# A change to a kernel

A Trainium2 kernel in Tile for eight cores. Each change is traced through the code before it is run; then its result is given, and at the end why.

## The inputs

From the reference program:

~~~python
D_MODEL = 2048
BATCH = 1
SEQ = 256
DEPTH = 2
CHUNK = 64
EPS = 1e-6
N_EVEN = (DEPTH + 1) // 2
N_ODD = DEPTH // 2
GMLP_BLOCK = 128
A_HEADS = 8
A_HEAD_DIM = D_MODEL // 2 // A_HEADS
D_A = A_HEADS * A_HEAD_DIM
POOL_WINDOWS = (2, 4, 8, 16)
B_GROUPS = len(POOL_WINDOWS)
B_GROUP_DIM = D_MODEL // 2 // B_GROUPS
D_B = B_GROUPS * B_GROUP_DIM
C_HEADS = 16
Q_LORA = 512
KV_LORA = 512
NOPE_DIM = 128
ROPE_DIM = 64
V_DIM = 128
ROPE_THETA = 10000.0
Q_BLOCK = 128
D_FF = -(-8 * D_MODEL // (3 * 256)) * 256
kernel_name = "hybrid_gmlp_pool_mla_stream_trunk"
_drawn_inputs = setup_float32
def setup_float32(seed: int = 0) -> dict:
    key = jax.random.key(0)
    ks = jax.random.split(key, 24)
    f32 = jnp.float32
    def w(k, shape, fan_in):
        return jax.random.normal(k, shape, f32) * (fan_in ** -0.5)
    def gain(k, shape):
        return 1.0 + 0.05 * jax.random.normal(k, shape, f32)
    return {
        'x': jax.random.normal(ks[0], (BATCH, SEQ, D_MODEL), f32),
        'g_mix': gain(ks[1], (DEPTH, D_MODEL)),
        'g_ffn': gain(ks[2], (DEPTH, D_MODEL)),
        'g_final': gain(ks[3], (D_MODEL,)),
        'w_in_ab': w(ks[4], (N_EVEN, D_MODEL, 2 * D_A + D_B), D_MODEL),
        'g_v': gain(ks[5], (N_EVEN, D_A)),
        'w_s': w(ks[6], (N_EVEN, A_HEADS, GMLP_BLOCK, GMLP_BLOCK), GMLP_BLOCK),
        'b_s': 1.0 + 0.1 * jax.random.normal(ks[7], (N_EVEN, A_HEADS, GMLP_BLOCK), f32),
        'w_pool': w(ks[8], (N_EVEN, B_GROUPS, B_GROUP_DIM, B_GROUP_DIM), B_GROUP_DIM),
        'pool_scale': 1.0 + 0.1 * jax.random.normal(ks[9], (N_EVEN, D_B), f32),
        'w_out_ab': w(ks[10], (N_EVEN, D_A + D_B, D_MODEL), D_A + D_B),
        'w_in_c': w(ks[11], (N_ODD, D_MODEL, Q_LORA + KV_LORA + ROPE_DIM), D_MODEL),
        'g_cq': gain(ks[12], (N_ODD, Q_LORA)),
        'g_ckv': gain(ks[13], (N_ODD, KV_LORA)),
        'w_uq': w(ks[14], (N_ODD, Q_LORA, C_HEADS * (NOPE_DIM + ROPE_DIM)), Q_LORA),
        'w_ukv': w(ks[15], (N_ODD, KV_LORA, C_HEADS * (NOPE_DIM + V_DIM)), KV_LORA),
        'w_out_c': w(ks[16], (N_ODD, C_HEADS * V_DIM, D_MODEL), C_HEADS * V_DIM),
        'w_gate': w(ks[17], (DEPTH, D_MODEL, D_FF), D_MODEL),
        'w_up': w(ks[18], (DEPTH, D_MODEL, D_FF), D_MODEL),
        'w_down': w(ks[19], (DEPTH, D_FF, D_MODEL), D_FF),
    }
def setup_float32(seed=0):
    import zlib
    import numpy as np
    out = dict(_drawn_inputs(seed))
    spreads = {}
    factors = {'g_v': 3.106, 'g_cq': 8.0, 'g_ckv': 6.845}
    for name, (base, spread) in spreads.items():
        noise = np.random.default_rng([zlib.crc32(name.encode()), seed]).standard_normal(out[name].shape)
        drawn = base * np.exp(spread * noise) if base else spread * noise
        out[name] = __import__('jax').numpy.asarray(drawn.astype(out[name].dtype))
    for name, factor in factors.items():
        out[name] = (out[name] * factor).astype(out[name].dtype)
    return out
def setup_inputs():
    return {k: jnp.asarray(v).astype(jnp.bfloat16) for k, v in setup_float32(0).items()}
~~~

## The kernel

This version passes the check below. Parts that the changes do not touch are left out, as marked.

~~~python
import numpy as np
from contextlib import ExitStack
from concourse import mybir
import concourse.bass as bass
from concourse.libnrt import PhysicalAddress, get_dma_mask_from_physical, logical_to_physical_core_id
BF = mybir.dt.bfloat16
HF = mybir.dt.float16
F32 = mybir.dt.float32
ALU = mybir.AluOpType
ACTF = mybir.ActivationFunctionType
AX = mybir.AxisListType
BACKLOG = 2.6
NSEM = 37
A8 = ("core_a", "core_b", "hbm")
GROUPS = [list(range(8))]
EPS = 1e-6
WINDOWS = (2, 4, 8, 16)
def input_shard_spec():
    return {
        "g_ffn": (None, A8),
        "g_final": (A8,),
        "g_v": (None, A8),
# ... lines 23 to 34 left out
def band_table():
    t = np.arange(256)
    out = np.zeros((4, 128, 384), np.float16)
    for g, win in enumerate(WINDOWS):
        b = np.zeros((256, 256), np.float32)
        for tt in t:
            cnt = min(tt + 1, win)
            b[max(0, tt - win + 1):tt + 1, tt] = 1.0 / cnt
            b[tt, tt] -= 1.0
        out[g, :, 0:256] = b[0:128, :]
        out[g, :, 256:384] = b[128:256, 128:256]
    return out
def rope_table():
    pos = np.arange(256, dtype=np.float32)
    inv = (10000.0 ** (-np.arange(0, 64, 2, dtype=np.float32) / 64)).astype(np.float32)
    ang = inv[:, None] * pos[None, :]
    c, s = np.cos(ang), np.sin(ang)
    cos = np.concatenate([c, c, c, c], 0)
    sin = np.concatenate([-s, s, -s, s], 0)
    key = np.stack([np.concatenate([c, c], 0).T.reshape(2, 128, 64), np.concatenate([-s, s], 0).T.reshape(2, 128, 64)], 2)
    key = key.transpose(1, 0, 2, 3).reshape(128, 256)
    return np.concatenate([cos, sin, key], 1).astype(np.float32)
def kernel(tc, ins, outs):
    nc = tc.nc
    out = outs[0]
    ET = mybir.EngineType
    es = ExitStack()
    with es:
        W = es.enter_context(tc.sbuf_pool(name="w", bufs=1))
        C = es.enter_context(tc.sbuf_pool(name="c", bufs=1))
        T = es.enter_context(tc.sbuf_pool(name="t", bufs=2))
        P = es.enter_context(tc.psum_pool(name="p", bufs=1))
        es.enter_context(tc.manual_schedule(engines={ET.PE, ET.SP, ET.Pool, ET.DVE, ET.Activation}))
        band_d = nc.inline_tensor(band_table().reshape(4 * 128, 384), name="bandtab")
        rope_d = nc.inline_tensor(rope_table(), name="ropetab")
        eye_d = nc.inline_tensor(np.eye(128, dtype=np.float32), name="eyetab")
        def gup(nm, dt=F32):
            return P.tile([128, 512 if dt == F32 else 1024], dt, name=nm, tag="gu", bufs=6)
        def sm(nm, dt=F32):
            return P.tile([128, 512 if dt == F32 else 1024], dt, name=nm, tag="sm", bufs=2)
        SYNC = mybir.DependencyInfo(mybir.DependencyClass.Sync, mybir.DependencyReason.DATA)
        queue = []
        def ld(o, i, cost, limit=BACKLOG, after=None):
            d = nc.sync.dma_start(out=o, in_=i)
            if after is not None:
                tc.add_manual_dep(d.ins, after.ins.name, SYNC)
            queue.append((d, cost))
            total = 0.0
            for prev, c in reversed(queue):
                total += c
                if total > limit:
                    if prev is not d:
                        tc.add_manual_dep(d.ins, prev.ins.name, SYNC)
                    break
            return d
        w8 = W.tile([128, 16, 256], BF, name="xinw", tag="w_oc")
        xin = w8[:].rearrange("p k n -> p (k n)").rearrange("p (b f) -> p b f", b=2)
        eye = C.tile([128, 128], F32, name="eye")
        eyeb = C.tile([128, 128], BF, name="eyeb")
        gm = C.tile([16, 128], BF, name="gm")
        gr = C.tile([16, 128], BF, name="gr")
        gf = C.tile([128, 32], F32, name="gf")
        nc.sync.dma_start(out=eye[:], in_=eye_d[:, :])
        nc.scalar.dma_start(out=gm[:], in_=ins["g_mix"][0].rearrange("(j p) -> j p", p=128))
        ld(xin[:, 0, :], ins["x"][0, 0:128, :], 1.45, 99)
        nc.scalar.dma_start(out=xin[:, 1, :], in_=ins["x"][0, 128:256, :])
        pid = nc.sync.partition_id()
        G_MIX1, G_FFN, G_V, G_POOL, G_C = 16, 18, 22, 23, 24
        s1 = W.tile([128, 24 * 512], BF, name="s1", tag="s1")
        w_in = s1[:, 0:8192].rearrange("p (k n) -> p k n", k=16)
        w_oab = s1[:, 8192:12288].rearrange("p (k n) -> p k n", k=16)
        winab = ins["w_in_ab"][0].rearrange("(k p) n -> p k n", p=128)
        for kk in range(0, 16, 8):
            ld(w_in[:, kk:kk + 8, 256:384], winab[:, kk:kk + 8, bass.ds(1024 + pid * 128, 128)], 1.46, 99)
        ws_in = C.tile([128, 128], BF, name="ws_in")
        nc.sync.dma_start(out=ws_in[:], in_=ins["w_s"][0, 0])
        for kk in range(0, 16, 8):
            ld(w_in[:, kk:kk + 8, 384:512], winab[:, kk:kk + 8, bass.ds(pid * 128, 128)], 1.46, 5.0)
        for kk in range(0, 16, 4):
            ld(w_in[:, kk:kk + 4, 0:256], winab[:, kk:kk + 4, bass.ds(2048 + (pid // 2) * 256, 256)], 0.8, 5.0)
        nc.sync.dma_start(out=gr[0:2, :], in_=ins["g_mix"][1, bass.ds(pid * 256, 256)].rearrange("(j p) -> j p", p=128))
        nc.sync.dma_start(out=gr[2:6, :], in_=ins["g_ffn"][:, :].rearrange("l (j p) -> (l j) p", p=128))
        nc.sync.dma_start(out=gr[6:7, :], in_=ins["g_v"][:, :])
        nc.sync.dma_start(out=gr[7:8, :], in_=ins["pool_scale"][:, :])
        nc.sync.dma_start(out=gr[8:12, :], in_=ins["g_cq"][0].rearrange("(k p) -> k p", p=128))
        nc.sync.dma_start(out=gr[12:16, :], in_=ins["g_ckv"][0].rearrange("(k p) -> k p", p=128))
        bsb = C.tile([128, 128], BF, name="bsb")
        nc.sync.dma_start(out=bsb[:], in_=ins["b_s"][0, 0:1, :].to_broadcast([128, 128]))
        band = C.tile([128, 384], HF, name="band")
        nc.sync.dma_start(out=band[:], in_=band_d[bass.ds((pid // 2) * 128, 128), :])
        wp = C.tile([128, 2, 128], BF, name="wp")
        nc.sync.dma_start(out=wp[:], in_=ins["w_pool"][0, 0].rearrange("(k p) n -> p k n", p=128))
        xown = C.tile([128, 2, 256], BF, name="xown")
        ld(xown[:], ins["x"][0, :, bass.ds(pid * 256, 256)].rearrange("(b p) f -> p b f", p=128), 0.3)
        oab4 = ins["w_out_ab"][0].rearrange("(k p) n -> p k n", p=128)
        for kk in (0, 4, 8, 12):
            ld(w_oab[:, kk:kk + 4, :], oab4[:, kk:kk + 4, :], 0.8)
        def load_gu(layer, after=None):
            wg = W.tile([128, 16, 704], BF, name=f"wg{layer}", tag="wg")
            wu = W.tile([128, 16, 704], BF, name=f"wu{layer}", tag="wu")
            g4 = ins["w_gate"][layer].rearrange("(k p) n -> p k n", p=128)
            u4 = ins["w_up"][layer].rearrange("(k p) n -> p k n", p=128)
            for kt in range(16):
                limit = 2.2 if layer == 1 and kt < 7 else BACKLOG
                ld(wg[:, kt, :], g4[:, kt, :], 0.55, limit, after=after if kt == 3 else None)
                ld(wu[:, kt, :], u4[:, kt, :], 0.55, limit)
            return wg, wu
        def load_wd(layer, wd):
            src = ins["w_down"][layer].rearrange("(r f) n -> r f n", r=8)
            def tail():
                for r in range(8):
                    ld(wd[16 * r:16 * r + 16, 0:4, :], src[r, 640:704, :].rearrange("(p q) n -> p q n", q=4), 0.1)
            tail()
            for i in range(5):
                for h in range(2):
                    ld(wd[:, 4 + 8 * i + 4 * h:8 + 8 * i + 4 * h, :], src[4 * h:4 * h + 4, 128 * i:128 * i + 128, :].rearrange("r p n -> p r n"), 0.8)
        wg0, wu0 = load_gu(0)
        wd0 = W.tile([128, 44, 256], BF, name="wd0")
        load_wd(0, wd0)
        w_c = W.tile([128, 16, 128], BF, name="w_c")
        w_kr = W.tile([128, 16, 64], BF, name="w_kr")
        winc = ins["w_in_c"][0].rearrange("(k p) n -> p k n", p=128)
        for kk in range(0, 16, 4):
            ld(w_c[:, kk:kk + 4, :], winc[:, kk:kk + 4, bass.ds(pid * 128, 128)], 0.75)
            ld(w_kr[:, kk:kk + 4, :], winc[:, kk:kk + 4, 1024:1088], 0.4)
        w_uq = W.tile([128, 4, 384], BF, name="w_uq")
        for kk in range(0, 4, 2):
            ld(w_uq[:, kk:kk + 2, :], ins["w_uq"][0].rearrange("(k p) n -> p k n", p=128)[:, kk:kk + 2, :], 0.6)
        w_ukv = W.tile([128, 4, 512], BF, name="w_ukv")
        for kk in range(0, 4, 2):
            ld(w_ukv[:, kk:kk + 2, :], ins["w_ukv"][0].rearrange("(k p) n -> p k n", p=128)[:, kk:kk + 2, :], 0.8)
        zero = C.tile([128, 256], BF, name="zero")
        nc.vector.memset(zero[:], 0.0)
        wcount = [0]
        def warm(n):
            wcount[0] += 1
            pw = sm(f"warm{wcount[0]}")
            for i in range(n):
                nc.tensor.matmul(pw[:, 0:256], zero[:, 0:128], zero[:], start=i == 0, stop=i == n - 1, skip_group_check=True)
        warm(16)
        nc.scalar.preload_act_table(ACTF.Sqrt)
        nc.vector.tensor_copy(eyeb[:], eye[:])
        pgr = sm("pgr", BF)
        nc.tensor.transpose(pgr[:, 0:16], gm[:], eyeb[0:16, 0:16])
        nc.vector.tensor_copy(gf[:, 0:16], pgr[:, 0:16])
        epst = C.tile([128, 1], F32, name="epst")
        nc.gpsimd.memset(epst[:], EPS)
        onesf = C.tile([128, 128], F32, name="onesf")
        nc.gpsimd.memset(onesf[:], 1.0)
        onesb = C.tile([128, 128], BF, name="onesb")
        nc.gpsimd.memset(onesb[:], 1.0)
        onesD = C.tile([128, 1], F32, name="onesD")
        nc.gpsimd.memset(onesD[:], 1.0 / 2048)
        SM2 = 192.0
        indc = C.tile([128, 2], F32, name="indc")
        nc.gpsimd.memset(indc[:], 0.0)
        nc.gpsimd.memset(indc[0:8, 1:2], 1.0 / 512)
        nc.gpsimd.memset(indc[0:4, 1:2], 0.0)
        nc.gpsimd.memset(indc[0:4, 0:1], SM2 / 512)
        indk = C.tile([128, 128], F32, name="indk")
        nc.gpsimd.memset(indk[:], 0.0)
        nc.gpsimd.memset(indk[0:8, :], 1.0 / 512)
        nc.gpsimd.memset(indk[0:4, :], 0.0)
        indx = C.tile([128, 130], F32, name="indx")
        nc.gpsimd.memset(indx[:], EPS / 2048)
        nc.gpsimd.memset(indx[:, 0:1], EPS * SM2 / 2048)
        eps2 = C.tile([128, 1], F32, name="eps2")
        nc.gpsimd.memset(eps2[:], EPS * EPS)
        epsq = C.tile([128, 2], F32, name="epsq")
        nc.gpsimd.memset(epsq[:], 0.0)
        nc.gpsimd.memset(epsq[:, 0:1], EPS * EPS * (SM2 - 1) / 128)
        negt = C.tile([128, 64], BF, name="negt")
        nc.gpsimd.memset(negt[:], 0.0)
        nc.gpsimd.memset(negt[0:1, :], -1.0e30)
        indm = C.tile([128, 128], BF, name="indm")
        nc.gpsimd.memset(indm[:], 0.0)
        nc.gpsimd.memset(indm[0:1, 0:64], 1.0)
        stats = []
        for i in range(2):
            st = C.tile([128, 2, 128], F32, name=f"stat{i}")
            nc.gpsimd.memset(st[:], 0.0)
            stats.append(st)
        stats = [stats[i % 2] for i in range(5)]
        qr = C.tile([128, 256], HF, name="qr")
        xa = [C.tile([128, 16, 128], HF, name=f"xa{b}") for b in range(2)]
        xb = [C.tile([128, 16, 128], HF, name=f"xb{b}", tag=f"xb{b}") for b in range(2)]
        act = [[C.tile([128, 8, 2, 128], HF, name=f"act{b}{i}") for i in range(2)] for b in range(2)]
        act4 = C.tile([128, 8, 256], HF, name="act4")
        at = C.tile([128, 4, 256], HF, name="at_tail")
        a8 = act[0][0][:].rearrange("p r j t -> p r (j t)")
        y8 = act[0][1][:].rearrange("p r j t -> p r (j t)")
        ob8 = act[1]
        cbuf = [act4[:, :, b * 128:b * 128 + 128] for b in range(2)]
        vst = C.tile([128, 8, 2], F32, name="vst")
        fst = [C.tile([128, 8, 1], F32, name=f"fst{b}") for b in range(2)]
        BK = lambda b: slice(b * 128, b * 128 + 128)
        cur = {}
        def open_cc(n, shared):
            cm = tc.collective(replica_groups=GROUPS, shared_outs=shared, sems=n)
            cur["cm"] = cm
            cur["cc"] = cm.__enter__()
            cur["i"] = 0
        def close_cc():
            cur["cm"].__exit__(None, None, None)
        def ag(dst, src, pat="R p f -> S p R f", **kw):
            cc = cur["cc"]
            s = cc.sems[cur["i"]]
            cur["i"] += 1
            n = cc.remote_dma_broadcast_einops(dst, src, remote_sem=s, repeat=pat, **kw)
            cc.wait_inc(s, n, acquire=[dst])
        STAT = "R p f -> S (R p) f"
        def send_points(pairs):
            cc = cur["cc"]
            sems = [cc.sems[cur["i"] + n] for n in range(len(pairs))]
            cur["i"] += len(pairs)
            for arm in tc.SwitchCoreId([ET.Pool], n=128):
                rank = arm.logical % 8
                base = arm.logical - rank
                engines, peers = 0xffff, []
                for r in range(8):
                    ph = logical_to_physical_core_id(base + r)
                    engines &= get_dma_mask_from_physical(arm.pa.phys, ph)
                    peers.append(PhysicalAddress.from_phys(ph))
                inc = 8 * bin(engines).count("1")
                for sem, (dst, src) in zip(sems, pairs):
                    dsts = [bass.Dst(dst[:, rank, :], rid=pa.rid, pnc=pa.pnc, write_sem=sem.sem) for pa in peers]
                    cc.remote_dma_fused([bass.RemoteDMATransfer(dma_engine_mask=engines, srcs=[bass.Src(src)], dsts=dsts)])
            def wait():
                for sem, (dst, src) in zip(sems, pairs):
                    cc.wait_inc(sem, inc, acquire=[dst])
            return wait
        def mm(o, l, r, st, sp):
            nc.tensor.matmul(o, l, r, start=st, stop=sp, skip_group_check=True)
        def rsqrt(o, ms, scale=1.0):
            nc.scalar.activation(o, ms, ACTF.Sqrt, bias=epst[:, 0:1], scale=scale)
            nc.vector.reciprocal(o, o)
        def rsqrt_ln(o, ms, bias=None):
            nc.scalar.activation(o, ms, ACTF.Ln, bias=epst[:, 0:1] if bias is None else bias)
            nc.scalar.activation(o, o, ACTF.Exp, scale=-0.5)
        def send_stat(sqs, stat, b, nm):
            ps = sm("ss_" + nm)
            for j, s in enumerate(sqs):
                mm(ps[:, 0:128], onesb[:], s, j == 0, j == len(sqs) - 1)
            row = T.tile([1, 128], F32, name="row_" + nm, tag="row")
            nc.vector.tensor_copy(row[:], ps[0:1, 0:128])
            ag(stat[0:8, b, :], row[:], STAT)
        def diag_row(cols, nm):
            n = len(cols)
            pr = sm("row_" + nm)
            for b, col in enumerate(cols):
                dg = T.tile([128, 128], F32, name=f"dg_{nm}{b}", tag="dg", bufs=2)
                nc.vector.tensor_scalar_mul(dg[:], eye[:], col)
                mm(pr[:, BK(b)], onesf[:], dg[:], b == 0, b == n - 1)
            rs = C.tile([128, n * 128], F32, name="rsr_" + nm, tag=f"rsr{n}", bufs=4 // n)
            nc.scalar.copy(rs[:], pr[:, 0:n * 128])
            return rs
        def stat_col(stat, b, nm):
            ps = sm("col_" + nm)
            mm(ps[:, 0:1], stat[:, b, :], onesD[:], True, True)
            rc = C.tile([128, 1], F32, name="rc_" + nm)
            return ps, rc
        open_cc(NSEM, [t[:] for t in (*xa, *xb, at, *act[0], *act[1], act4, vst, *fst, stats[0], stats[1])])
        xss = C.tile([128, 2], F32, name="xss")
        sqx = W.tile([128, 2048], BF, name="sqx", tag="wmix")
        for b in range(2):
            if b == 0:
                nc.scalar.activation(sqx[:], xin[:, b, :], ACTF.Square, accum_out=xss[:, b:b + 1])
            for q in range(2):
                ptx = gup(f"ptx{b}{q}", BF)
                for k in range(8):
                    kt = 8 * q + k
                    nc.tensor.transpose(ptx[:, BK(k)], xin[:, b, kt * 128:kt * 128 + 128], eyeb[:])
                if b == 1 and q == 1:
                    for k in range(8):
                        nc.scalar.activation(xa[b][:, 8 + k, :], ptx[:, BK(k)], ACTF.Copy, scale=gf[:, 8 + k:9 + k])
                    continue
                for k in range(0, 8, 4):
                    kt = 8 * q + k
                    nc.vector.tensor_mul(xa[b][:, kt:kt + 4, :], ptx[:, k * 128:k * 128 + 512].rearrange("p (k t) -> p k t", k=4), gf[:, kt:kt + 4].unsqueeze(2).to_broadcast([128, 4, 128]))
        nc.scalar.activation(sqx[:], xin[:, 1, :], ACTF.Square, accum_out=xss[:, 1:2])
        rsc = C.tile([128, 2], F32, name="rsc")
        rsqrt(rsc[:], xss[:], 1.0 / 2048)
        pv_ = gup("pvv")
        for b in range(2):
            for kt in range(16):
                mm(pv_[:, BK(b)], xa[b][:, kt, :], w_in[:, kt, 256:384], b == 0 and kt == 0, kt == 15)
        vt = C.tile([128, 2, 128], F32, name="vt", tag="sB")
        vh_ = C.tile([128, 2, 128], HF, name="vh_")
        vss = C.tile([128, 2], F32, name="vss")
        vsq = C.tile([128, 2, 128], F32, name="vsq", tag="sE")
        for b in range(2):
            nc.scalar.activation(vt[:, b, :], pv_[:, BK(b)], ACTF.Gelu_apprx_tanh, scale=rsc[:, b:b + 1])
            nc.scalar.activation(vsq[:, b, :], vt[:, b, :], ACTF.Square, accum_out=vss[:, b:b + 1])
        ag(vst[:], vss[:])
        pu = gup("pu")
        for b in range(2):
            for kt in range(16):
                mm(pu[:, BK(b)], w_in[:, kt, 384:512], xa[b][:, kt, :], b == 0 and kt == 0, kt == 15)
        rsr = diag_row([rsc[:, 0:1], rsc[:, 1:2]], "0")
        u1 = C.tile([128, 256], F32, name="u1", tag="sC")
        ut = C.tile([128, 256], F32, name="ut", tag="sD")
        nc.vector.tensor_mul(u1[:], pu[:, 0:256], rsr[:])
        nc.scalar.activation(ut[:], u1[:], ACTF.Gelu_apprx_tanh)
        pws = sm("wst", BF)
        nc.tensor.transpose(pws[:, 0:128], ws_in[:], eyeb[:])
        wst = C.tile([128, 128], BF, name="wst")
        nc.vector.tensor_copy(wst[:], pws[:, 0:128])
        nc.vector.memset(wst[64:128, 0:64], 0.0)
        pz = [gup(f"pz{b}") for b in range(2)]
        zt = C.tile([128, 2, 256], HF, name="zt", tag="sG")
        def zmm(b):
            for kt in range(16):
                mm(pz[b][:, 0:256], xa[b][:, kt, :], w_in[:, kt, 0:256], kt == 0, kt == 15)
        zmm(0)
        vs2 = C.tile([128, 2], F32, name="vs2")
        rsv = C.tile([128, 2], F32, name="rsv")
        nc.vector.reduce_sum(vs2[:], vst[:].rearrange("p r b -> p b r"), axis=AX.X)
        rsqrt(rsv[:], vs2[:], 1.0 / 1024)
        pmix = gup("pmix")
        for b in range(2):
            nc.vector.tensor_scalar_mul(vh_[:, b, :], vt[:, b, :], rsv[:, b:b + 1])
            mm(pmix[:, BK(b)], vh_[:, b, :], wst[:], b == 0, True)
        pgr2 = sm("pgr2", BF)
        nc.tensor.transpose(pgr2[:, 0:16], gr[:], eyeb[0:16, 0:16])
        nc.vector.tensor_copy(gf[:, 16:32], pgr2[:, 0:16])
        ptr = sm("xtr", BF)
        res = C.tile([128, 2, 256], F32, name="res0", tag="res", bufs=2)
        resg = C.tile([128, 2, 256], F32, name="resg0", tag="resg", bufs=2)
# ... lines 363 to 365 left out
        nc.scalar.copy(res[:].rearrange("p j t -> p (j t)"), ptr[:, 0:512])
        nc.vector.tensor_scalar_mul(zt[:, 0, :], pz[0][:, 0:256], rsc[:, 0:1])
        mg = C.tile([128, 2, 128], F32, name="mg", tag="sE")
        atile = C.tile([128, 256], HF, name="atile")
        nc.vector.scalar_tensor_tensor(mg[:], pmix[:, 0:256].rearrange("p (b t) -> p b t", b=2), gf[:, G_V:G_V + 1], bsb[:].unsqueeze(1).to_broadcast([128, 2, 128]), ALU.mult, ALU.add)
        nc.vector.tensor_mul(atile[:], mg[:].rearrange("p b t -> p (b t)"), ut[:])
        ag(a8, atile[:])
        for j in range(2):
            nc.gpsimd.tensor_scalar_mul(resg[:, j, :], res[:, j, :], gf[:, G_FFN + j:G_FFN + j + 1])
        zmm(1)
        nc.vector.tensor_scalar_mul(zt[:, 1, :], pz[1][:, 0:256], rsc[:, 1:2])
        pd = [gup(f"pd{c}") for c in range(2)]
        dt_ = C.tile([128, 2, 256], HF, name="dt", tag="sH")
# ... lines 379 to 383 left out
        py = gup("py")
        for c in range(2):
            mm(py[:, 0:256], wp[:, c, :], dt_[:, c, :], c == 0, c == 1)
        yt = C.tile([128, 256], HF, name="yt")
        nc.vector.tensor_scalar_mul(yt[:], py[:, 0:256], gf[:, G_POOL:G_POOL + 1])
        ag(y8, yt[:])
        state = {"res": res, "resg": resg}
        def project(late, early, gcol, gnext, dst, nm, mid=None):
            pm = [gup(f"pm{nm}{b}") for b in range(2)]
            res_o, resg_o = state["res"], state["resg"]
            res_n = C.tile([128, 2, 256], F32, name="res" + nm, tag="res", bufs=2)
            resg_n = C.tile([128, 2, 256], F32, name="resg" + nm, tag="resg", bufs=2)
            for b in range(2):
                for n, (w, r) in enumerate(early):
                    for j in range(2):
                        mm(pm[b][:, BK(j)], w[:, BK(j)], r(b), n == 0 and j == 0, False)
            sqs = []
            for b in range(2):
                for n, (w, r) in enumerate(late(b)):
                    if b == 1 and n == 20 and mid is not None:
                        mid(sqs)
                    for j in range(2):
                        mm(pm[b][:, BK(j)], w[:, BK(j)], r(b), n == 0 and j == 0 and not early, n == len(late(b)) - 1)
                pj = pm[b][:, 0:256].rearrange("p (j t) -> p j t", j=2)
                xg = T.tile([128, 2, 128], HF, name=f"xg_{nm}{b}", tag="xg")
                for j in range(2):
                    nc.vector.scalar_tensor_tensor(xg[:, j, :], pj[:, j, :], gf[:, gcol + j:gcol + j + 1], resg_o[:, j, BK(b)], ALU.mult, ALU.add)
                ag(dst[b][:].rearrange("p (r j) t -> p r (j t)", j=2), xg[:].rearrange("p j t -> p (j t)"))
                nc.vector.tensor_add(res_n[:, :, BK(b)], pj, res_o[:, :, BK(b)])
                sq = T.tile([128, 2, 128], BF, name=f"sq_{nm}{b}", tag="sq", bufs=4)
                nc.scalar.activation(sq[:], res_n[:, :, BK(b)], ACTF.Square)
                sqs.append([sq[:, j, :] for j in range(2)])
            def lazy():
                for j in range(2):
                    nc.gpsimd.tensor_scalar_mul(resg_n[:, j, :], res_n[:, j, :], gf[:, gnext + j:gnext + j + 1])
            state["res"], state["resg"], state["lazy"] = res_n, resg_n, lazy
            return sqs
        sq1 = project(lambda b: [(w_oab[:, 8 + r, :], lambda b, r=r: y8[:, r, BK(b)]) for r in range(8)],
                      [(w_oab[:, r, :], lambda b, r=r: a8[:, r, BK(b)]) for r in range(8)], G_FFN, G_MIX1, xb, "1")
        SPLIT = 10
        def ffn_up(layer, wg, wu, x2, sqs, stat, nm):
            wmix = W.tile([128, 16, 128], BF, name=f"wmix{layer}", tag="wmix")
            ps = [[gup(f"pg{nm}{b}{i}") for i in range(3)] for b in range(2)]
            def mixcopy(k0, k1):
                nc.vector.tensor_copy(wmix[:, k0:k1, 0:64], wg[:, k0:k1, 640:704])
                nc.vector.tensor_copy(wmix[:, k0:k1, 64:128], wu[:, k0:k1, 640:704])
            def pairmm(b, i, kt):
                o = (i % 2) * 256
                p = ps[b][i // 2]
                x = x2[b][:, kt, :]
                mm(p[:, o:o + 128], wg[:, kt, i * 128:i * 128 + 128], x, kt == 0 and i % 2 == 0, kt == 15)
                mm(p[:, o + 128:o + 256], wu[:, kt, i * 128:i * 128 + 128], x, False, kt == 15)
            def mixmm(b, kt):
                mm(ps[b][2][:, 256:384], wmix[:, kt, :], x2[b][:, kt, :], False, kt == 15)
            def bank(b, i):
                for kt in range(SPLIT, 16):
                    pairmm(b, 2 * i, kt)
                    if i < 2:
                        pairmm(b, 2 * i + 1, kt)
                    else:
                        mixmm(b, kt)
            def finish(b, i, rs):
                p = ps[b][i][:].rearrange("p (a t) -> p a t", a=4)
                tg = T.tile([128, 2, 2, 128], HF, name=f"tg{nm}{b}{i}", tag="tg", bufs=2)
                nc.vector.tensor_mul(tg[:].rearrange("p i g t -> p (i g) t"), p, rs[:].unsqueeze(1).to_broadcast([128, 4, 128]))
                sg = T.tile([128, 2, 128], HF, name=f"sg{nm}{b}{i}", tag="sg", bufs=2)
                nc.scalar.activation(sg[:], tg[:, :, 0, :], ACTF.Silu)
                ta = T.tile([128, 2, 128], HF, name=f"a{nm}{b}{i}", tag="a", bufs=3)
# ... lines 452 to 457 left out
            def finish_last(rss):
                tm = T.tile([128, 2, 3, 128], HF, name=f"tm{nm}", tag="tm", bufs=1)
# ... lines 460 to 462 left out
                sg = T.tile([128, 2, 128], HF, name=f"sgl{nm}", tag="sg", bufs=2)
                nc.scalar.activation(sg[:], tm[:, :, 0, :], ACTF.Silu)
                ta = T.tile([128, 2, 128], HF, name=f"al{nm}", tag="a", bufs=3)
# ... lines 466 to 468 left out
                uu = T.tile([64, 2, 128], HF, name=f"uu{nm}", tag="uu", bufs=1)
                nc.scalar.copy(uu[:], tm[64:128, :, 2, :])
                sgt = T.tile([64, 2, 128], HF, name=f"sgt{nm}", tag="sgt", bufs=1)
                nc.scalar.activation(sgt[:], tm[0:64, :, 2, :], ACTF.Silu)
                tt = T.tile([64, 2, 128], HF, name=f"ta{nm}", tag="ta", bufs=1)
# ... lines 474 to 477 left out
            def some(b, k0, k1):
                for kt in range(k0, k1):
                    for i in range(5):
                        pairmm(b, i, kt)
            def norm(b):
                pcol, rc = stat_col(stat, b, f"{nm}{b}")
                (rsqrt if layer == 0 else rsqrt_ln)(rc[:], pcol[:, 0:1])
                cols.append(rc[:])
# ... lines 486 to 505 left out
            for b, i in ((0, 0), (0, 1), (0, 2), (1, 2), (1, 0), (1, 1)):
                bank(b, i)
                if i < 2:
                    finish(b, i, rss[b])
                    if layer == 0 and (b, i) == (0, 1):
                        waits.append(send_points(points))
                elif b == 1:
                    finish_last(rss)
            for w in waits:
                w()
        ffn_up(0, wg0, wu0, xb, sq1, stats[1], "f0")
        nc.scalar.preload_act_table_set("natural_log_exp_and_others")
        def act_tiles(b):
            p01 = [(4 + 8 * (2 * i + e) + r, act[b][i][:, r, e, :]) for i in range(2) for r in range(8) for e in range(2)]
            p4 = [(36 + r, act4[:, r, BK(b)]) for r in range(8)] + [(q, at[:, q, BK(b)]) for q in range(4)]
            return p01 + p4 if b == 0 else p4 + p01
        gsel = C.tile([128, 1], F32, name="gsel")
        vpid = nc.vector.partition_id()
        nc.vector.tensor_copy(gsel[:], gf[:, bass.ds(vpid + G_C, 1)])
        eyeh = C.tile([128, 128], HF, name="eyeh")
        nc.vector.tensor_copy(eyeh[:], eye[:])
        sq2 = project(lambda b: [(wd0[:, kt, :], lambda b, r=r: r) for kt, r in act_tiles(b)], [], G_MIX1, G_FFN + 2, xa, "2",
                      mid=lambda sqs: send_stat(sqs[0], stats[2], 0, "20"))
        w_qq = W.tile([128, 2, 4, 2, 64], BF, name="w_qq", tag="wmix")
        w_qr, w_qs = w_qq[:, 0], w_qq[:, 1]
        uqh = w_uq[:].rearrange("p k (h n) -> p k h n", h=2)
        def prep_rope_weights():
            nc.vector.tensor_copy(w_qr, uqh[:, :, :, 128:192])
            nc.scalar.copy(w_qs[:, :, :, 0:32], uqh[:, :, :, 160:192])
            nc.scalar.copy(w_qs[:, :, :, 32:64], uqh[:, :, :, 128:160])
        ropet = C.tile([128, 2, 256], F32, name="ropet")
        ropek = C.tile([128, 2, 2, 64], F32, name="ropek")
        gfin = C.tile([128, 256], BF, name="gfin")
        pck = [gup(f"pck{b}") for b in range(2)]
        sqc = []
        rc2 = C.tile([128, 2], F32, name="rc2")
        def latent(b):
            for kt in range(16):
                mm(pck[b][:, 0:128], w_c[:, kt, :], xa[b][:, kt, :], kt == 0, kt == 15)
            ctb = T.tile([128, 128], HF, name=f"ctb{b}", tag="ctb")
            nc.vector.tensor_scalar_mul(ctb[:], pck[b][:, 0:128], gsel[:, 0:1])
            ag(cbuf[b], ctb[:])
            sq = T.tile([128, 128], BF, name=f"sqc{b}", tag="sqc")
            nc.scalar.activation(sq[:], pck[b][:, 0:128], ACTF.Square)
            sqc.append(sq)
        def rope_key(b):
            for kt in range(16):
                mm(pck[b][:, 128:192], xa[b][:, kt, :], w_kr[:, kt, :], False, kt == 15)
        def stream_stat():
            pm2 = sm("col_2")
            for b in range(2):
                mm(pm2[:, b:b + 1], stats[2][:, b, :], onesD[:], b == 0, b == 1)
            rsqrt_ln(rc2[:], pm2[:, 0:2])
        pqk = [gup(f"pqk{b}") for b in range(2)]
        prv = [gup(f"prv{b}") for b in range(2)]
        qn = C.tile([128, 2, 256], HF, name="qn")
        kn = C.tile([128, 2, 256], HF, name="kn")
        kr = C.tile([128, 256], HF, name="kr")
        vb = C.tile([128, 2, 256], HF, name="vb")
        rsn = C.tile([128, 2, 130], F32, name="rsn")
        def up_q(b):
            c = cbuf[b]
            for h in range(2):
                for k in range(4):
                    mm(pqk[b][:, 256 * h:256 * h + 128], w_uq[:, k, 192 * h:192 * h + 128], c[:, k, :], k == 0 and h == 0, k == 3)
                for k in range(4):
                    mm(pqk[b][:, 256 * h + 128:256 * h + 256], w_ukv[:, k, 256 * h:256 * h + 128], c[:, 4 + k, :], False, k == 3)
        def up_rv(b):
            c = cbuf[b]
            for k in range(4):
                mm(prv[b][:, 0:128], w_qr[:, k].rearrange("p h n -> p (h n)"), c[:, k, :], k == 0, k == 3)
            for k in range(4):
                mm(prv[b][:, 128:256], w_qs[:, k].rearrange("p h n -> p (h n)"), c[:, k, :], False, k == 3)
            for k in range(4):
                vv = w_ukv[:, k, :].rearrange("p (h n) -> p h n", h=2)[:, :, 128:256]
                mm(prv[b][:, 256:512], c[:, 4 + k, :], vv, False, k == 3)
        def up_stats(b):
            pms = sm(f"pms{b}")
            sl, sx = stats[3][:, b, :], stats[2][:, b, :]
            mm(pms[:, 0:2], sl, indc[:], True, False)
            mm(pms[:, 0:2], sx, indx[:, 0:2], False, False)
            mm(pms[:, 0:2], onesf[:], epsq[:], False, True)
            mm(pms[:, 2:130], indk[:], sl, False, False)
            mm(pms[:, 2:130], indx[:, 2:130], sx, False, True)
            rsqrt_ln(rsn[:, b, :], pms[:, 0:130], eps2[:, 0:1])
        khs = [None, None]
        def key_rot(b):
            kk = T.tile([128, 3, 64], F32, name=f"kk{b}", tag="tm", bufs=1)
            kh = khs[b] = T.tile([128, 2, 64], HF, name=f"kh{b}", tag="kh", bufs=2)
            p, rc = pck[b][:, 128:192], rc2[:, b:b + 1]
            nc.vector.scalar_tensor_tensor(kk[:, 0, :], p, rc, ropek[:, b, 0, :], ALU.mult, ALU.mult)
            nc.vector.scalar_tensor_tensor(kk[:, 1, 0:32], p[:, 32:64], rc, ropek[:, b, 1, 0:32], ALU.mult, ALU.mult)
            nc.vector.scalar_tensor_tensor(kk[:, 1, 32:64], p[:, 0:32], rc, ropek[:, b, 1, 32:64], ALU.mult, ALU.mult)
            nc.vector.tensor_add(kh[:], kk[:, 0:1, :].to_broadcast([128, 2, 64]), kk[:, 1:2, :].to_broadcast([128, 2, 64]))
        def key_turn():
            pkt = sm("pkt", HF)
            for b in range(2):
                nc.tensor.transpose(pkt[:, BK(b)], khs[b][:].rearrange("p a d -> p (a d)"), eyeh[:])
            nc.scalar.copy(kr[:], pkt[:, 0:256])
        def q_evac(b):
            q4 = pqk[b][:].rearrange("p (h a t) -> p h a t", h=2, a=2)
            nc.scalar.copy(qn[:, :, BK(b)], q4[:, :, 0, :])
            q12 = T.tile([128, 2, 128], F32, name=f"q12{b}", tag="q12", bufs=1)
            nc.vector.tensor_mul(q12[:], prv[b][:, 0:256].rearrange("p (a t) -> p a t", a=2), ropet[:, :, BK(b)])
            nc.vector.tensor_add(qr[:, BK(b)], q12[:, 0, :], q12[:, 1, :])
            nc.scalar.activation(vb[:, b, :], prv[b][:, 256:512], ACTF.Copy, scale=rsn[:, b, 1:2])
        def k_evac(b):
            q4 = pqk[b][:].rearrange("p (h a t) -> p h a t", h=2, a=2)
            nc.vector.tensor_mul(kn[:, :, BK(b)], q4[:, :, 1, :], rsn[:, b, 2:130].unsqueeze(1).to_broadcast([128, 2, 128]))
        mx = C.tile([128, 2, 2], F32, name="mx")
        nm_ = C.tile([128, 2, 2], F32, name="nmx")
        ssum = C.tile([128, 2, 2], F32, name="ssum")
        rinv = C.tile([128, 2, 2], F32, name="rinv")
        pSs = [None, None]
        def scores(b):
            nk = 128 * (b + 1)
            pSs[b] = [gup(f"pS{b}{h}") for h in range(2)]
            for h in range(2):
                pS = pSs[b][h]
                mm(pS[:, 0:nk], qn[:, h, BK(b)], kn[:, h, 0:nk], True, False)
                mm(pS[:, 0:nk], qr[64 * h:64 * h + 64, BK(b)], kr[64 * h:64 * h + 64, 0:nk], False, False)
                mm(pS[:, nk - 64:nk], indm[:], negt[:], False, True)
        pts_, pt_ = [None, None], [None, None]
        def softmax_a(b):
            nk = 128 * (b + 1)
            s = [p[:, 0:nk] for p in pSs[b]]
            pt = pt_[b] = T.tile([128, 2, nk], HF, name=f"pt{b}", tag="tg", bufs=2)
            for h in range(2):
                nc.vector.reduce_max(mx[:, b, h:h + 1], s[h], axis=AX.X)
                nc.vector.tensor_scalar(nm_[:, b, h:h + 1], mx[:, b, h:h + 1], rsn[:, b, 0:1], -1.0, ALU.mult, ALU.mult)
                nc.scalar.activation(pt[:, h, :], s[h], ACTF.Exp, bias=nm_[:, b, h:h + 1], scale=rsn[:, b, 0:1], accum_out=ssum[:, b, h:h + 1])
        def softmax_b(b):
            nb = b + 1
            pts = pts_[b] = T.tile([128, 2, nb, 128], HF, name=f"pts{b}", tag="tg", bufs=2)
            for h in range(2):
                nc.vector.reciprocal(rinv[:, b, h:h + 1], ssum[:, b, h:h + 1])
                dg = T.tile([128, 128], HF, name=f"dgp{b}{h}", tag="dgp")
                nc.vector.tensor_scalar_mul(dg[:], eyeh[:], rinv[:, b, h:h + 1])
                pT = sm(f"pT{b}{h}")
                for k in range(nb):
                    mm(pT[:, BK(k)], pt_[b][:, h, BK(k)], dg[:], k == 0, True)
                src = pT[:, 0:nb * 128]
                if h == 0:
                    nc.scalar.copy(pts[:, h].rearrange("p k t -> p (k t)"), src)
                else:
                    nc.vector.tensor_copy(pts[:, h].rearrange("p k t -> p (k t)"), src)
        def attend_b(b):
            po = gup(f"po{b}")
            for h in range(2):
                for k in range(b + 1):
                    mm(po[:, BK(h)], vb[:, k, BK(h)], pts_[b][:, h, k, :], h == 0 and k == 0, k == b)
            ob = T.tile([128, 256], HF, name=f"ob{b}", tag="ob")
            nc.vector.tensor_copy(ob[:], po[:, 0:256])
            ag(ob8[b][:].rearrange("p r h t -> p r (h t)"), ob[:])
        latent(0)
        rope_key(0)
        prep_rope_weights()
        warm(4)
        send_stat(sq2[1], stats[2], 1, "21")
        send_stat([sqc[0][:]], stats[3], 0, "c0")
        latent(1)
        rope_key(1)
        send_stat([sqc[1][:]], stats[3], 1, "c1")
        c1_sent = cur["cc"].last_trigger
        w_oc = W.tile([128, 16, 256], BF, name="w_oc", tag="w_oc")
        ld(ropet[:].rearrange("p a t -> p (a t)"), rope_d[:, 0:512], 0.8, after=c1_sent)
        ld(ropek[:].rearrange("p b a d -> p (b a d)"), rope_d[:, 512:768], 0.4)
        ld(gfin[:], ins["g_final"][:].unsqueeze(0).to_broadcast([128, 256]), 0.2)
        oc4 = ins["w_out_c"][0].rearrange("(k p) n -> p k n", p=128)
        for kk in range(0, 16, 4):
            ld(w_oc[:, kk:kk + 4, :], oc4[:, kk:kk + 4, :], 0.8)
        state["lazy"]()
        stream_stat()
        up_stats(0)
# ... lines 680 to 696 left out
        attend_b(0)
        warm(4)
        softmax_b(1)
        attend_b(1)
        warm(16)
        wg1, wu1 = load_gu(1, cur["cc"].last_trigger)
        s1b = W.tile([128, 24 * 512], BF, name="s1b", tag="s1")
        wd1 = s1b[:, 0:44 * 256].rearrange("p (k n) -> p k n", k=44)
        load_wd(1, wd1)
        sq3 = project(lambda b: [(w_oc[:, 2 * r + h, :], lambda b, r=r, h=h: ob8[b][:, r, h, :]) for r in range(8) for h in range(2)],
                      [], G_FFN + 2, None, xb, "3")
        ffn_up(1, wg1, wu1, xb, sq3, stats[4], "f1")
        nc.scalar.preload_act_table_set("natural_log_exp_and_others")
        pf = [gup(f"pf{b}") for b in range(2)]
        for b in range(2):
            for j in range(2):
                mm(pf[b][:, BK(j)], state["res"][:, j, BK(b)], eye[:], j == 0, False)
            for n, (kt, r) in enumerate(act_tiles(b)):
                mm(pf[b][:, 0:256], r, wd1[:, kt, :], False, n == 43)
            xo = T.tile([128, 256], HF, name=f"xo{b}", tag="xg")
            fss = C.tile([128, 1], F32, name=f"fss{b}")
            fsq = T.tile([128, 256], F32, name=f"fsq{b}", tag="q12", bufs=1)
            nc.scalar.activation(fsq[:], pf[b][:, 0:256], ACTF.Square, accum_out=fss[:])
            ag(fst[b][:], fss[:])
            nc.vector.tensor_mul(xo[:], pf[b][:, 0:256], gfin[:])
            ag(xa[b][:].rearrange("p (r j) t -> p r (j t)", j=2), xo[:])
            frs = C.tile([128, 1], F32, name=f"frs{b}")
# ... lines 724 to 726 left out
            yo = C.tile([128, 2048], BF, name=f"yo{b}", tag=f"xb{b}")
# ... lines 728 to 736 left out
~~~

## The check

Each version is built for the chip and then run in the instruction-level simulator with its race detector on. The run must end, and the outputs must be finite and agree with the reference within bounds. A version can fail by a data race, a semaphore race, a deadlock, NaN or inf, wrong values, a read of memory that it has not written, or a refusal by the build. The simulator fills memory that was never written with NaN and refuses most reads of bytes that still belong to an earlier tile. Tile gives a tile its slot at its first write; tiles of one tag take their slots in the order in which the code first writes them, while other ready work may be reordered; a deadlock over slots is found when the kernel is built.

## Change 1, to the kernel above

~~~diff
--- before.py
+++ after.py
@@ -88,6 +88,8 @@
                     break
             return d
         w8 = W.tile([128, 16, 256], BF, name="xinw", tag="w_oc")
+        xtw = W.tile([128, 2, 16, 128], HF, name="xtw", tag="wd0")
+        xt = [xtw[:, b] for b in range(2)]
         xin = w8[:].rearrange("p k n -> p (k n)").rearrange("p (b f) -> p b f", b=2)
         eye = C.tile([128, 128], F32, name="eye")
         eyeb = C.tile([128, 128], BF, name="eyeb")
@@ -136,7 +138,7 @@
             u4 = ins["w_up"][layer].rearrange("(k p) n -> p k n", p=128)
             for kt in range(16):
                 limit = 2.2 if layer == 1 and kt < 7 else BACKLOG
-                ld(wg[:, kt, :], g4[:, kt, :], 0.55, limit, after=after if kt == 3 else None)
+                ld(wg[:, kt, :], g4[:, kt, :], 0.55, limit, after=after if kt == 5 else None)
                 ld(wu[:, kt, :], u4[:, kt, :], 0.55, limit)
             return wg, wu
         def load_wd(layer, wd):
@@ -149,7 +151,7 @@
                 for h in range(2):
                     ld(wd[:, 4 + 8 * i + 4 * h:8 + 8 * i + 4 * h, :], src[4 * h:4 * h + 4, 128 * i:128 * i + 128, :].rearrange("r p n -> p r n"), 0.8)
         wg0, wu0 = load_gu(0)
-        wd0 = W.tile([128, 44, 256], BF, name="wd0")
+        wd0 = W.tile([128, 44, 256], BF, name="wd0", tag="wd0")
         load_wd(0, wd0)
         w_c = W.tile([128, 16, 128], BF, name="w_c")
         w_kr = W.tile([128, 16, 64], BF, name="w_kr")
@@ -163,6 +165,12 @@
         w_ukv = W.tile([128, 4, 512], BF, name="w_ukv")
         for kk in range(0, 4, 2):
             ld(w_ukv[:, kk:kk + 2, :], ins["w_ukv"][0].rearrange("(k p) n -> p k n", p=128)[:, kk:kk + 2, :], 0.8)
+        ropet = C.tile([128, 2, 256], F32, name="ropet")
+        ropek = C.tile([128, 2, 2, 64], F32, name="ropek")
+        gfin = C.tile([128, 256], BF, name="gfin")
+        ld(ropek[:].rearrange("p b a d -> p (b a d)"), rope_d[:, 512:768], 0.4)
+        ld(ropet[:].rearrange("p a t -> p (a t)"), rope_d[:, 0:512], 0.8)
+        ld(gfin[:], ins["g_final"][:].unsqueeze(0).to_broadcast([128, 256]), 0.2)
         zero = C.tile([128, 256], BF, name="zero")
         nc.vector.memset(zero[:], 0.0)
         wcount = [0]
@@ -177,6 +185,34 @@
         pgr = sm("pgr", BF)
         nc.tensor.transpose(pgr[:, 0:16], gm[:], eyeb[0:16, 0:16])
         nc.vector.tensor_copy(gf[:, 0:16], pgr[:, 0:16])
+        stats = []
+        for i in range(2):
+            st = C.tile([128, 2, 128], F32, name=f"stat{i}")
+            nc.gpsimd.memset(st[:], 0.0)
+            stats.append(st)
+        stats = [stats[i % 2] for i in range(5)]
+        qr = C.tile([128, 256], HF, name="qr")
+        xa = [C.tile([128, 16, 128], HF, name=f"xa{b}") for b in range(2)]
+        xb = [C.tile([128, 16, 128], HF, name=f"xb{b}", tag=f"xb{b}") for b in range(2)]
+        act = [[C.tile([128, 8, 2, 128], HF, name=f"act{b}{i}") for i in range(2)] for b in range(2)]
+        act4 = C.tile([128, 8, 256], HF, name="act4")
+        at = C.tile([128, 4, 256], HF, name="at_tail")
+        a8 = act[0][0][:].rearrange("p r j t -> p r (j t)")
+        y8 = act[0][1][:].rearrange("p r j t -> p r (j t)")
+        ob8 = act[1]
+        cbuf = [act4[:, :, b * 128:b * 128 + 128] for b in range(2)]
+        vst = C.tile([128, 8, 2], F32, name="vst")
+        fst = [C.tile([128, 8, 1], F32, name=f"fst{b}") for b in range(2)]
+        BK = lambda b: slice(b * 128, b * 128 + 128)
+        cur = {}
+        def open_cc(n, shared):
+            cm = tc.collective(replica_groups=GROUPS, shared_outs=shared, sems=n)
+            cur["cm"] = cm
+            cur["cc"] = cm.__enter__()
+            cur["i"] = 0
+        def close_cc():
+            cur["cm"].__exit__(None, None, None)
+        open_cc(NSEM, [t[:] for t in (*xa, *xb, at, *act[0], *act[1], act4, vst, *fst, stats[0], stats[1])])
         epst = C.tile([128, 1], F32, name="epst")
         nc.gpsimd.memset(epst[:], EPS)
         onesf = C.tile([128, 128], F32, name="onesf")
@@ -209,33 +245,6 @@
         indm = C.tile([128, 128], BF, name="indm")
         nc.gpsimd.memset(indm[:], 0.0)
         nc.gpsimd.memset(indm[0:1, 0:64], 1.0)
-        stats = []
-        for i in range(2):
-            st = C.tile([128, 2, 128], F32, name=f"stat{i}")
-            nc.gpsimd.memset(st[:], 0.0)
-            stats.append(st)
-        stats = [stats[i % 2] for i in range(5)]
-        qr = C.tile([128, 256], HF, name="qr")
-        xa = [C.tile([128, 16, 128], HF, name=f"xa{b}") for b in range(2)]
-        xb = [C.tile([128, 16, 128], HF, name=f"xb{b}", tag=f"xb{b}") for b in range(2)]
-        act = [[C.tile([128, 8, 2, 128], HF, name=f"act{b}{i}") for i in range(2)] for b in range(2)]
-        act4 = C.tile([128, 8, 256], HF, name="act4")
-        at = C.tile([128, 4, 256], HF, name="at_tail")
-        a8 = act[0][0][:].rearrange("p r j t -> p r (j t)")
-        y8 = act[0][1][:].rearrange("p r j t -> p r (j t)")
-        ob8 = act[1]
-        cbuf = [act4[:, :, b * 128:b * 128 + 128] for b in range(2)]
-        vst = C.tile([128, 8, 2], F32, name="vst")
-        fst = [C.tile([128, 8, 1], F32, name=f"fst{b}") for b in range(2)]
-        BK = lambda b: slice(b * 128, b * 128 + 128)
-        cur = {}
-        def open_cc(n, shared):
-            cm = tc.collective(replica_groups=GROUPS, shared_outs=shared, sems=n)
-            cur["cm"] = cm
-            cur["cc"] = cm.__enter__()
-            cur["i"] = 0
-        def close_cc():
-            cur["cm"].__exit__(None, None, None)
         def ag(dst, src, pat="R p f -> S p R f", **kw):
             cc = cur["cc"]
             s = cc.sems[cur["i"]]
@@ -293,7 +302,6 @@
             mm(ps[:, 0:1], stat[:, b, :], onesD[:], True, True)
             rc = C.tile([128, 1], F32, name="rc_" + nm)
             return ps, rc
-        open_cc(NSEM, [t[:] for t in (*xa, *xb, at, *act[0], *act[1], act4, vst, *fst, stats[0], stats[1])])
         xss = C.tile([128, 2], F32, name="xss")
         sqx = W.tile([128, 2048], BF, name="sqx", tag="wmix")
         for b in range(2):
@@ -305,19 +313,18 @@
                     kt = 8 * q + k
                     nc.tensor.transpose(ptx[:, BK(k)], xin[:, b, kt * 128:kt * 128 + 128], eyeb[:])
                 if b == 1 and q == 1:
-                    for k in range(8):
-                        nc.scalar.activation(xa[b][:, 8 + k, :], ptx[:, BK(k)], ACTF.Copy, scale=gf[:, 8 + k:9 + k])
-                    continue
-                for k in range(0, 8, 4):
+                    for k in range(4, 8):
+                        nc.scalar.activation(xt[b][:, 8 + k, :], ptx[:, BK(k)], ACTF.Copy, scale=gf[:, 8 + k:9 + k])
+                for k in range(0, 4 if b == 1 and q == 1 else 8, 4):
                     kt = 8 * q + k
-                    nc.vector.tensor_mul(xa[b][:, kt:kt + 4, :], ptx[:, k * 128:k * 128 + 512].rearrange("p (k t) -> p k t", k=4), gf[:, kt:kt + 4].unsqueeze(2).to_broadcast([128, 4, 128]))
+                    nc.vector.tensor_mul(xt[b][:, kt:kt + 4, :], ptx[:, k * 128:k * 128 + 512].rearrange("p (k t) -> p k t", k=4), gf[:, kt:kt + 4].unsqueeze(2).to_broadcast([128, 4, 128]))
         nc.scalar.activation(sqx[:], xin[:, 1, :], ACTF.Square, accum_out=xss[:, 1:2])
         rsc = C.tile([128, 2], F32, name="rsc")
         rsqrt(rsc[:], xss[:], 1.0 / 2048)
         pv_ = gup("pvv")
         for b in range(2):
             for kt in range(16):
-                mm(pv_[:, BK(b)], xa[b][:, kt, :], w_in[:, kt, 256:384], b == 0 and kt == 0, kt == 15)
+                mm(pv_[:, BK(b)], xt[b][:, kt, :], w_in[:, kt, 256:384], b == 0 and kt == 0, kt == 15)
         vt = C.tile([128, 2, 128], F32, name="vt", tag="sB")
         vh_ = C.tile([128, 2, 128], HF, name="vh_")
         vss = C.tile([128, 2], F32, name="vss")
@@ -329,7 +336,7 @@
         pu = gup("pu")
         for b in range(2):
             for kt in range(16):
-                mm(pu[:, BK(b)], w_in[:, kt, 384:512], xa[b][:, kt, :], b == 0 and kt == 0, kt == 15)
+                mm(pu[:, BK(b)], w_in[:, kt, 384:512], xt[b][:, kt, :], b == 0 and kt == 0, kt == 15)
         rsr = diag_row([rsc[:, 0:1], rsc[:, 1:2]], "0")
         u1 = C.tile([128, 256], F32, name="u1", tag="sC")
         ut = C.tile([128, 256], F32, name="ut", tag="sD")
@@ -344,7 +351,7 @@
         zt = C.tile([128, 2, 256], HF, name="zt", tag="sG")
         def zmm(b):
             for kt in range(16):
-                mm(pz[b][:, 0:256], xa[b][:, kt, :], w_in[:, kt, 0:256], kt == 0, kt == 15)
+                mm(pz[b][:, 0:256], xt[b][:, kt, :], w_in[:, kt, 0:256], kt == 0, kt == 15)
         zmm(0)
         vs2 = C.tile([128, 2], F32, name="vs2")
         rsv = C.tile([128, 2], F32, name="rsv")
@@ -533,9 +540,6 @@
             nc.vector.tensor_copy(w_qr, uqh[:, :, :, 128:192])
             nc.scalar.copy(w_qs[:, :, :, 0:32], uqh[:, :, :, 160:192])
             nc.scalar.copy(w_qs[:, :, :, 32:64], uqh[:, :, :, 128:160])
-        ropet = C.tile([128, 2, 256], F32, name="ropet")
-        ropek = C.tile([128, 2, 2, 64], F32, name="ropek")
-        gfin = C.tile([128, 256], BF, name="gfin")
         pck = [gup(f"pck{b}") for b in range(2)]
         sqc = []
         rc2 = C.tile([128, 2], F32, name="rc2")
@@ -668,12 +672,9 @@
         send_stat([sqc[1][:]], stats[3], 1, "c1")
         c1_sent = cur["cc"].last_trigger
         w_oc = W.tile([128, 16, 256], BF, name="w_oc", tag="w_oc")
-        ld(ropet[:].rearrange("p a t -> p (a t)"), rope_d[:, 0:512], 0.8, after=c1_sent)
-        ld(ropek[:].rearrange("p b a d -> p (b a d)"), rope_d[:, 512:768], 0.4)
-        ld(gfin[:], ins["g_final"][:].unsqueeze(0).to_broadcast([128, 256]), 0.2)
         oc4 = ins["w_out_c"][0].rearrange("(k p) n -> p k n", p=128)
         for kk in range(0, 16, 4):
-            ld(w_oc[:, kk:kk + 4, :], oc4[:, kk:kk + 4, :], 0.8)
+            ld(w_oc[:, kk:kk + 4, :], oc4[:, kk:kk + 4, :], 0.8, after=c1_sent if kk == 0 else None)
         state["lazy"]()
         stream_stat()
         up_stats(0)
@@ -698,7 +699,7 @@
         warm(4)
         softmax_b(1)
         attend_b(1)
-        warm(16)
+        warm(6)
         wg1, wu1 = load_gu(1, cur["cc"].last_trigger)
         s1b = W.tile([128, 24 * 512], BF, name="s1b", tag="s1")
         wd1 = s1b[:, 0:44 * 256].rearrange("p (k n) -> p k n", k=44)
~~~

### Trace

1. Hunks in diff order.
 - `xtw` [128,2,16,128] HF is added in pool `W` with `tag="wd0"`, and `xt` is its two slices.
 - `load_gu`: the `after` dependency moves from `kt == 3` to `kt == 5`.
 - `wd0` gets an explicit `tag="wd0"`.
 - `ropet`, `ropek` and `gfin`, with their three loads, move up behind the `w_ukv` loads.
 - The block from `stats` to `close_cc` moves above the `epst` memset, and `open_cc(NSEM, ...)` moves with it.
 - The input transposes now evacuate to `xt`. For b=1, q=1 the split becomes ACT for k 4..7 and DVE for k 0..3.
 - The `pv_`, `pu` and `zmm` matmuls read `xt` in place of `xa`.
 - The old rope and `gfin` declarations and loads go. `after=c1_sent` moves to the first `w_oc` load.
 - `warm(16)` becomes `warm(6)`.

2. Slot of tag `wd0`. `W` is opened with `bufs=1`, so the tag has one slot, sized to the larger tile. `wd0` takes 44·256·2 = 22528 bytes per partition and `xtw` takes 2·16·128·2 = 8192. The slot therefore stays at 22528 bytes and the tag adds no space. The two tiles must use it one after the other. The question is which comes first.

3. First writes of the two tiles in code order. The call `W.tile(... name="xtw", tag="wd0")` stands first, but it writes nothing. The statement under the check says that a tile gets its slot at its first write, and that tiles of one tag are first written in the order in which the code writes them.
 - First write of `wd0`: `load_wd(0, wd0)`, right after `wg0, wu0 = load_gu(0)`. Its `tail()` issues `ld(wd[16 * r:16 * r + 16, 0:4, :], ...)` for r=0, partitions 0..15, columns 0:4.
 - First write of `xtw`: `nc.vector.tensor_mul(xt[b][:, kt:kt + 4, :], ...)` with b=0, q=0, kt=0. It stands in the transpose loop after `open_cc`, the `ag` and `project` helpers' neighbours and `sqx`, far below `load_wd(0, wd0)`.
 No other line between them writes `xt` or `xtw`; `xt = [xtw[:, b] for b in range(2)]` only slices. So `wd0` takes the slot and `xtw` is second.

4. When is `wd0` released? Its readers are the matmuls of `sq2 = project(lambda b: [(wd0[:, kt, :], ...) ...])`. The last is in b=1, the last of 44 entries. Only after that matmul may the slot pass to `xtw`, so the first `tensor_mul` into `xt[0]` has to wait for project "2".

5. Can project "2" run without `xt`? Trace the data.
 - Project "2" multiplies `wd0` by `act`, `act4` and `at`. These come from `ffn_up(0, ...)`, which uses `xb`.
 - `xb` is sent by project "1" from `pm1`, made of `a8` and `y8`.
 - `a8` comes from `atile`, from `pmix` and `ut`; `pmix` comes from `vt`, which comes from `pv_`.
 - `pv_` is `mm(pv_[:, BK(b)], xt[b][:, kt, :], ...)`, 32 matmuls that read `xt`.
 The lines of `ffn_up` that are left out cannot break this, because `y8` and `a8` already rest on `xt` before it.
 The engine queues close the same loop: `tc.manual_schedule` names all five engines, and the `xt` evacuation precedes project "2" in DVE order, as the `pv_` matmuls do in PE order.

6. Could the order of the two tiles be swapped by rescheduling? The loads sit on SP and the evacuation on DVE, so the engines alone would allow DVE to go first. The stated tag rule fixes the order to the code's. The other tags reused early agree with it. `xinw` of tag `w_oc` is written by `ld(xin[:, 0, :], ...)` long before `w_oc`; `s1` is loaded before `s1b`; `sqx` is written before `wmix0`. In each the early user is also written first in the code. Tag `wd0` is the one where the early user is written second. The cycle is: `xt` write waits for release of `wd0`; release waits for project "2"; project "2" waits for `pv_`; `pv_` waits for `xt`. The build meets it over slots.

7. The transpose split. For b=1, q=1, ACT writes index 8+k for k=4..7, that is 12..15. The DVE loop `range(0, 4 ..., 4)` gives k=0, kt=8, writing 8..11. All other (b,q) give kt 8q and 8q+4, four each. All 16 are written in both blocks. ACT and DVE both read the same `ptx11` bank. The Trainium skill's PSUM page says that reads by two engines of one bank and quadrant collide too. Tile serializes same-bank accesses of two engines, so that closes the concern. Operands are legal: PSUM in, HF SBUF out.

8. `xa` without its local writes. Its first writer becomes `ag(dst[b]...)` of project "2" with `dst = xa`, followed by `cc.wait_inc(s, n, acquire=[dst])`; `latent(b)` reads after that. `xb` already had exactly this life, with remote writes only, in `shared_outs`. Writer precedes reader.

9. The moved `open_cc`. The zeroing `nc.gpsimd.memset(st[:], 0.0)` for both `stats` still stands before it. `epst`, `onesf` and the rest are local and not in the shared list, and are still memset before their readers. `cur["i"]` starts at 0 before the first `ag(vst[:], vss[:])`; the number of sends is unchanged, so NSEM=37 still fits.

10. The rope loads. The three `ld` calls write the whole of `ropek`, `ropet` and `gfin` before `key_rot`, `q_evac` and the final `tensor_mul`. The names are defined earlier than any closure uses them. `c1_sent` is assigned one line above `w_oc`, so the new `after` argument has a value. `ropet` and its neighbours have no shared tag, so being loaded early takes no slot from anything.

11. `kt == 5` and `warm(6)`. For layer 0 `after` is None. For layer 1, kt 0..4 may load sooner, but the `wg` and `wu` slots are still released by the `ffn_up(0)` reads and the wmix copies. `warm(6)` runs i=0..5 with start at 0 and stop at 5 on its own `sm` tile. Only pacing alters.

12. Weighing. The transpose coverage, the remote life of `xa`, the moved collective and the loads each close on printed lines. The slot order of tag `wd0` does not close: the cycle holds on every schedule under the stated tag rule, and is met at build. The forecast is a slot deadlock.

Verdict before the run: it deadlocks (chance of passing: 7 in 100).

### Result

The version deadlocked.

~~~text
concourse.bass_interp.DeadlockException: Deadlock detected!
Tile xtw_109 (needed by I-346, InstActivation from kernel.py::317) is waiting for a slot of tag 'wd0' of pool 'w' (bufs=1); all of that tag's slots are held by wd0_184.
If the tiles on a line above must be live at the same time, raise bufs= for their tag or give some of them another tag.
Core 0, ins I-314, InstTensorTensor from kernel.py::320 deadlocked waiting for instruction I-313, InstTensorTensor from kernel.py::320 to start in instruction I-314
Core 0, ins I-324, InstTensorTensor from kernel.py::320 deadlocked waiting for instruction I-314, InstTensorTensor from kernel.py::320 to start in instruction I-324
Core 0, ins I-347, InstActivation from kernel.py::317 deadlocked waiting for instruction I-346, InstActivation from kernel.py::317 to start in instruction I-347
Core 0, ins I-348, InstActivation from kernel.py::317 deadlocked waiting for instruction I-346, InstActivation from kernel.py::317 to start in instruction I-348
Core 0, ins I-349, InstActivation from kernel.py::317 deadlocked waiting for inst
~~~

## Trying a fix

Steps 3 to 6 found it: xtw_109, needed by ACT's I-346, waits for the one slot of tag 'wd0', held by wd0_184; I-313 and I-314 are DVE's writes of it. The cut message agrees. Loading wd0 after the last xt reader, zmm(1), keeps the sharing.

~~~diff
--- before.py
+++ after.py
@@ -152,6 +152,4 @@
                     ld(wd[:, 4 + 8 * i + 4 * h:8 + 8 * i + 4 * h, :], src[4 * h:4 * h + 4, 128 * i:128 * i + 128, :].rearrange("r p n -> p r n"), 0.8)
         wg0, wu0 = load_gu(0)
-        wd0 = W.tile([128, 44, 256], BF, name="wd0", tag="wd0")
-        load_wd(0, wd0)
         w_c = W.tile([128, 16, 128], BF, name="w_c")
         w_kr = W.tile([128, 16, 64], BF, name="w_kr")
@@ -381,4 +379,6 @@
             nc.gpsimd.tensor_scalar_mul(resg[:, j, :], res[:, j, :], gf[:, G_FFN + j:G_FFN + j + 1])
         zmm(1)
+        wd0 = W.tile([128, 44, 256], BF, name="wd0", tag="wd0")
+        load_wd(0, wd0)
         nc.vector.tensor_scalar_mul(zt[:, 1, :], pz[1][:, 0:256], rsc[:, 1:2])
         pd = [gup(f"pd{c}") for c in range(2)]
~~~

The xt writes now come first in the code and take the slot; zmm(1) is the last reader, and nothing it needs rests on wd0. The later SP loads belong to w_oc and layer 1, so the wait on SP closes no cycle. The slot stays 22528 bytes. The risk is a second fault in the moved collective or in the remote-only life of xa, which the build deadlock hid; the trace closes both. Chance of passing: 88 in 100.

The patched version passed the check.

The run confirms the cause and the new order of the two first writes; it does not show how much of the old overlap is left, and the patched version was not run on a chip. The patch cures the fault for the check and keeps the whole change. It gives up loading `wd0` beside the transposes, which sharing the slot forbids, and `wd0` now comes behind the `w_c` to `gfin` loads on SP. That the later SP loads belong only to `w_oc` and layer 1 is read from the printed lines; some lines behind `zmm(1)` are left out, and for those the passing run is the evidence.

## Why change 1 failed

The rule that decides is the statement under the check: tiles of one tag are first written in the order in which the code writes them, whatever the order of their `tile()` calls. With `bufs=1` the tile written first must finish all its uses without the other. Before the change `wd0` had no other tile on its slot, and the transposes went to `xa`, which shares no tag.

On a chip. The build stops while the instructions are being ordered, so no program exists and nothing reaches a chip.

The trace in hindsight. Steps 3 to 6 decide the case: the order of the two first writes and the cycle hold.

Step 6 is right that among the tags it names only `wd0` has its early user written second: `w_oc`, `s1` and `wmix` are as stated. It is incomplete where it puts the evacuation on DVE alone, since ACT writes indices 12 to 15 of block 1, as step 7 says. Step 4 expected the first `tensor_mul` to wait; the message gives an Activation as the instruction that needs the tile, with multiplies also stuck.

Recounted: 22528 and 8192 bytes, 44 entries, and `kt` 8 to 11 and 12 to 15 all hold. Two side remarks are inexact, and neither touches the cause. Step 3 places the transpose loop after neighbours of `project`, but `project` is defined below the loop. Step 11 says that `kt` 0 to 4 may load sooner, but `kt` 0 to 2 already stood ahead of the `after` dependency, so only 3 and 4 are newly ahead of it.

The patched version passed with steps 8 to 11 left as they were: the remote life of `xa`, the moved collective, the rope loads and the pacing hid no second fault that the check finds.

To carry over. When a new tile is put on the tag of an existing one with a single slot, compare the lines of their first writes, not of their `tile()` calls: the tile written first must be able to finish all its reads without the other.
